# A change to a kernel

A Trainium2 kernel in Tile. Each change is traced through the code before it is run; then its result is given, and at the end why.

## The inputs

From the reference program:

~~~python
D_MODEL = 1024
BATCH = 1
SEQ = 512
DEPTH = 2
PLE_DIM = 256
HEAD_DIM = 64
SB_WIDTH = D_MODEL // 4
SB_HEADS = SB_WIDTH // HEAD_DIM
MLA_WIDTH = D_MODEL // 2
MLA_HEADS = MLA_WIDTH // HEAD_DIM
MLA_NOPE_DIM = 64
MLA_ROPE_DIM = 32
MLA_V_DIM = HEAD_DIM
MLA_Q_RANK = 384
MLA_KV_RANK = 256
CONV_WIDTH = D_MODEL // 4
CONV_K = 3
MIX_WIDTH = SB_WIDTH + MLA_WIDTH + CONV_WIDTH
IN_SIZES = (SB_WIDTH, SB_WIDTH, SB_WIDTH,
            MLA_Q_RANK, MLA_KV_RANK, MLA_ROPE_DIM,
            CONV_WIDTH, CONV_WIDTH, CONV_WIDTH)
IN_WIDTH = sum(IN_SIZES)
D_FF = 2816
Q_BLOCK = 128
ROPE_BASE = 10000.0
EPS = 1e-6
NEG_INF = -1e30
N_HEADS_A = 12
N_KV_A = 4
IDX_HEADS = 8
IDX_DIM = 64
IDX_ROPE_DIM = 32
TOPK_MAX = 256
DIL_PATTERNS = ((128, 1), (512, 4), (2048, 16))
HEADS_PER_DIL = 4
N_MEM_HEADS = 4
MEM_TOKENS = 256
D_FF_2 = ((8 * D_MODEL // 3 + 255) // 256) * 256
BLK = 128
ROPE_THETA = 10000.0
NEG = -1e30
A_IN = sum(A_SIZES)
B_IN = sum(B_SIZES)
def setup_inputs(seed=0):
    out = dict(first_inputs(seed))
    for name, value in second_inputs(seed + 1).items():
        if name != "x":
            out[name + "_2"] = value
    return out
def setup_inputs(seed=0):
    import zlib
    import numpy as np
    out = dict(_drawn_inputs(seed))
    spreads = {}
    factors = {'g_mla_q': 6.565,
     'g_mla_kv': 4.512,
     'g_ple_pre': 3.488,
     'l0_norm_mix_2': 7.922,
     'l0_norm_mem_2': 8.0,
     'l0_norm_ffn_2': 7.766,
     'l1_norm_mix_2': 8.0,
     'l1_norm_mem_2': 22.373,
     'l1_norm_ffn_2': 21.551}
    for name, (base, spread) in spreads.items():
        noise = np.random.default_rng([zlib.crc32(name.encode()), seed]).standard_normal(out[name].shape)
        drawn = base * np.exp(spread * noise) if base else spread * noise
        out[name] = __import__('jax').numpy.asarray(drawn.astype(out[name].dtype))
    for name, factor in factors.items():
        out[name] = (out[name] * factor).astype(out[name].dtype)
    return out
~~~

## The kernel

This version passes the check below. Parts that the changes do not touch are left out, as marked.

~~~python
from contextlib import ExitStack
import concourse.bass as bass
import concourse.tile as tile
from concourse import mybir
import concourse._compat as _compat
def _quiet(msg, *args, **kwargs):
    pass
_compat.warn_once_per_call_stack = _quiet
_compat.log.warn_once_per_call_stack = _quiet
try:
    bass.log.warn_once_per_call_stack = _quiet
except Exception:
# ... lines 13 to 23 left out
FULL = (0, 512)
HALF_A = (0, 256)
HALF_B = (256, 512)
GAINS1 = ["g_ffn1_pre", "g_ffn1_post", "g_mix_pre", "g_mix_post",
          "g_ffn2_pre", "g_ffn2_post", "g_ple_pre", "g_ple_post"]
GAINS2 = ["l0_norm_mix_2", "l0_norm_mem_2", "l0_norm_ffn_2",
          "l1_norm_mix_2", "l1_norm_mem_2", "l1_norm_ffn_2", "final_norm_2"]
def gain_columns():
    cols, n = {}, 0
    for i in range(2):
# ... lines 34 to 36 left out
        cols["g_mla_q", i] = n
        n += 3
        cols["g_mla_kv", i] = n
# ... lines 40 to 46 left out
class Net:
    def __init__(self, tc, t):
        self.tc, self.nc, self.t = tc, tc.nc, t
        nc = tc.nc
        self.T, self.S, self.V, self.G = nc.tensor, nc.scalar, nc.vector, nc.gpsimd
        self.n = 0
        self.stage = "s"
        self.gcol, _ = gain_columns()
    def nm(self, s):
        self.n += 1
        return f"{self.stage}_{s}_{self.n}"
    def tl(self, role, dt=F32):
        pool, tag, bufs = self.roles[role]
        return pool.tile([128, 512], dt, tag=tag, name=self.nm(tag), bufs=bufs)
    def two(self, role):
        return self.tl(role, F32R), self.tl(role, F32R)
    def ps(self, tag):
        return self.pp.tile([128, 512], F32, tag=tag, name=self.nm(tag))
    def small(self, w=4):
        return self.pc.tile([128, w], F32, tag=f"sm{w}", bufs=48, name=self.nm("sm"))
    def g(self, name, i, k):
        c = self.gcol[name, i] + k
        return self.gt[:, c:c + 1]
    def split(self, h, l, src, scale=None, eng=None):
        if scale is None:
            self.S.copy(h, src)
            (eng or self.V).tensor_tensor(l, src, h.bitcast(F32), op=ALU.subtract)
        else:
            self.S.activation(h, src, AF.Copy, scale=scale)
            self.V.scalar_tensor_tensor(l, src, scale, h.bitcast(F32), op0=ALU.mult, op1=ALU.subtract)
    def chunk(self, src, nb, width=128):
        n = nb * width
        raw = self.pw.tile([128, 1024], F32, tag="raw", bufs=self.n_raw, name=self.nm("raw"))
        self.nc.sync.dma_start(raw[:, :n].rearrange("p (b w) -> p b w", w=width), src)
        h = self.pw.tile([128, 1024], F32R, tag="wh", bufs=self.n_w, name=self.nm("wh"))
        l = self.pw.tile([128, 1024], F32R, tag="wl", bufs=self.n_w, name=self.nm("wl"))
        self.S.copy(h[:, :n], raw[:, :n])
        self.w_eng.tensor_tensor(l[:, :n], raw[:, :n], h[:, :n].bitcast(F32), op=ALU.subtract)
        return h, l
    def fm(self, name, m):
        a = self.t[name]
        return self.chunk(a[m], a.shape[2])
    def mm3(self, out, wh, wl, xh, xl, start, stop):
        T = self.T
        T.matmul(out, wh, xh, start=start, stop=False)
        T.matmul(out, wh, xl, start=False, stop=False)
        T.matmul(out, wl, xh, start=False, stop=stop)
    def gemm_tile(self, out, w, X, r=FULL, off=0):
        h, l = w
        n = len(X)
        c0, c1 = r
# ... lines 98 to 108 stand in the diff
                    self.mm3(p[:, :256], h[:, b], l[:, b], X[k][0][:, r[0]:r[1]], X[k][1][:, r[0]:r[1]],
                             k == 0, k == len(X) - 1)
# ... lines 111 to 117 stand in the diff
            if factor is None:
                self.V.tensor_tensor(out[rows, c0:c1], ap[rows, :], by[rows, c0:c1], op=ALU.mult)
            else:
                self.V.scalar_tensor_tensor(out[rows, c0:c1], ap[rows, :], factor, by[rows, c0:c1],
                                            op0=ALU.mult, op1=ALU.mult)
    def gemm_tok(self, out, ws, X, ts, width):
        n = len(X)
        per = 1024 // width
        T = self.T
        for k in range(n):
            h, l = ws[k // per]
            b = slice((k % per) * width, (k % per + 1) * width)
            xh, xl = X[k][0][:, ts], X[k][1][:, ts]
# ... lines 131 to 151 stand in the diff
        if post != 1.0:
            rp = self.small()
            self.V.tensor_scalar(rp[:, :nb], rc[:, :nb], post, None, op0=ALU.mult)
            rc = rp
        if R is not None:
            q = self.ps(tag)
            for b in range(nb):
                self.T.matmul(q[:, b * 128:(b + 1) * 128], rc[:, b:b + 1].to_broadcast([128, 128]),
                              self.ident, start=True, stop=True)
            self.S.copy(R[:, c0:c1], q[:, :c1 - c0])
        return rc
    def new_X(self, n=8):
        return [self.two("X") for _ in range(n)]
    def split_x(self, X, gname, i, r, k):
# ... lines 166 to 179 stand in the diff
        from concourse.masks import make_identity
        self.ident = pc.tile([128, 128], F32, name="ident")
        make_identity(nc, self.ident)
        self.identb = pc.tile([128, 128], BF, name="identb")
        V.tensor_copy(self.identb, self.ident)
        self.ones = pc.tile([128, 1], F32, name="ones")
        V.memset(self.ones, 1.0)
        self.mhalf = pc.tile([128, 4], F32, name="mhalf")
        V.memset(self.mhalf, -0.5)
        _, ng = gain_columns()
        self.gt = pc.tile([128, ng], F32, name="gains")
        nc.scalar.dma_start(self.gt, self.t["gains"])
# ... lines 192 to 196 left out
        G.affine_select(m2, m, pattern=[[-1, 128]], compare_op=ALU.is_ge, fill=-NEG, base=0, channel_multiplier=1)
# ... lines 198 to 200 left out
        G.affine_select(m3, m, pattern=[[-1, 128]], compare_op=ALU.is_gt, fill=NEG, base=0, channel_multiplier=1)
# ... lines 202 to 211 left out
        self.dupr = pc.tile([128, 128], F32, name="dupr")
        V.memset(self.dupr, 0.0)
        for a in (64, 96):
            V.tensor_tensor(self.dupr[:, a:a + 32], self.ident[:, 64:96], self.ident[:, 96:128], op=ALU.add)
# ... lines 216 to 218 left out
    def table(self, pos, c, out, keep_rows=None):
        V = self.V
        col = lambda j: self.cst[:, c + j:c + j + 1]
        ang, n = self.tl("e"), self.tl("e")
        V.tensor_scalar(ang, pos, col(0), None, op0=ALU.mult)
        big = 12582912.0
        V.tensor_scalar(n, ang, 0.15915494309189535, col(1), op0=ALU.mult, op1=ALU.add)
        V.tensor_scalar(n, n, big, big, op0=ALU.add, op1=ALU.subtract)
        c1 = 6.28125
        c2 = 0.0019350051879882812
        c3 = 3.019916050195114e-07
        for cc in (c1, c2, c3):
            V.scalar_tensor_tensor(ang, n, -cc, ang, op0=ALU.mult, op1=ALU.add)
        V.tensor_scalar(ang, ang, col(2), 3.1415925, op0=ALU.add, op1=ALU.min)
        V.tensor_scalar(ang, ang, -3.1415925, None, op0=ALU.max)
        self.S.activation(ang, ang, AF.Sin)
        V.tensor_scalar(out, ang, col(3), None, op0=ALU.mult)
    def pos_rows(self, name):
        pi = self.tl("e", I32)
        src = self.t[name]
        self.nc.scalar.dma_start(pi, src.to_broadcast([128, 512]))
        pf = self.tl("e")
        self.V.tensor_copy(pf, pi)
        return pf
    def ffn_up(self, X, wname, R_fn, hid):
        V, S, G = self.V, self.S, self.G
        nf = 22
        R = None
        def finish(f, pg, pu, r):
            c0, c1 = r
            w = c1 - c0
            t = self.tl("m")
            V.tensor_tensor(t[:, c0:c1], pg[:, :w], R[:, c0:c1], op=ALU.mult)
            S.activation(t[:, c0:c1], t[:, c0:c1], AF.Silu)
            G.tensor_tensor(t[:, c0:c1], t[:, c0:c1], R[:, c0:c1], op=ALU.mult)
            a = self.tl("m")
            V.tensor_tensor(a[:, c0:c1], pu[:, :w], t[:, c0:c1], op=ALU.mult)
            self.split(hid[f][0][:, c0:c1], hid[f][1][:, c0:c1], a[:, c0:c1])
        first = 1
        done = self.gemm_start(wname, 0, 2 * first, X)
        R = R_fn()
        for r, pss in done:
            for f in range(first):
                finish(f, pss[2 * f], pss[2 * f + 1], r)
        for f in range(first, nf):
            pss = []
            for c in (2 * f, 2 * f + 1):
                w = self.fm(wname, c)
                p = self.ps("mm")
                self.gemm_tile(p, w, X)
                pss.append(p)
            finish(f, pss[0], pss[1], FULL)
    def ffn_down(self, hid, wname, consume, halves):
        a = self.t[wname]
        cuts = ((0, 8), (8, 15), (15, 22))
        for m in range(8):
            ws = [self.chunk(a[m, :, k0:k1], k1 - k0) for k0, k1 in cuts]
            for r in ((HALF_A, HALF_B) if halves and m == 7 else (FULL,)):
                p = self.ps("mm")
                c0, c1 = r
                for (k0, k1), (h, l) in zip(cuts, ws):
                    for k in range(k0, k1):
                        b = slice((k - k0) * 128, (k - k0 + 1) * 128)
                        self.mm3(p[:, :c1 - c0], h[:, b], l[:, b], hid[k][0][:, c0:c1], hid[k][1][:, c0:c1],
                                 k == 0, k == 21)
                consume(m, p, r)
    def out_tiles(self, w_fn, Y, order, consume, halves):
        todo = [(m, FULL) for m in range(8)]
        if halves:
            todo[6:] = [(m, r) for r in (HALF_A, HALF_B) for m in (6, 7)]
        ws = {}
        for m, r in todo:
            if m not in ws:
                ws[m] = w_fn(m)
            h, l = ws[m]
            p = self.ps("mm")
            c0, c1 = r
            for j, k in enumerate(order):
                b = slice(k * 128, (k + 1) * 128)
                self.mm3(p[:, :c1 - c0], h[:, b], l[:, b], Y[k][0][:, c0:c1], Y[k][1][:, c0:c1],
# ... lines 299 to 321 stand in the diff
        return X
    def plain_consumer(self, X, gname, i):
        def consume(m, p, r):
            c0, c1 = r
            self.V.tensor_tensor(self.x[m][:, c0:c1], p[:, :c1 - c0], self.x[m][:, c0:c1], op=ALU.add)
            if X is not None:
                self.split_x(X, gname, i, r, m)
        return consume
    def pair(self, role):
        t = self.tl(role, F32R)
        return t[:, 0:256], t[:, 256:512]
    def softmax_rows(self, parts):
        V, S = self.V, self.S
        n = len(parts)
        mn, den, rin = self.small(), self.small(), self.small()
        pss = []
        for j, (w, emit) in enumerate(parts):
            p = self.ps("at")
            emit(p)
            V.tensor_reduce(mn[:, j:j + 1], p[:, :w], axis=AX.X, op=ALU.min)
            pss.append(p)
# ... lines 343 to 347 left out
        for j, (w, _) in enumerate(parts):
            P = self.tl("m")
            S.activation(P[:, :w], pss[j][:, :w], AF.Exp, bias=low, scale=-1.0, accum_out=den[:, j:j + 1])
            out.append(P)
        d = den[:, 0:1]
        if n > 1:
            d = den[:, 2:3]
            V.tensor_tensor(d, den[:, 0:1], den[:, 1:2], op=ALU.add)
        V.reciprocal(rin[:, 0:1], d)
        for j, (w, _) in enumerate(parts):
            S.activation(out[j][:, :w], out[j][:, :w], AF.Copy, scale=rin[:, 0:1])
        return out
    def transpose_split(self, P, nblk, dh, dl):
        p = self.ps("tr")
# ... lines 362 to 364 left out
        self.S.copy(dh, v)
        self.V.tensor_tensor(dl, v, dh.bitcast(F32), op=ALU.subtract)
    def new_pt(self, n):
        return tuple(self.pa.tile([128, n, 256], F32R, tag=f"pt{x}{n}", name=self.nm("pt" + x), bufs=self.n_pt)
                     for x in "hl")
    def y_evac(self, Y, row0, out, src0, order=None):
        h, l = Y[0][row0:row0 + 64, :], Y[1][row0:row0 + 64, :]
        src = out[src0:src0 + 64, :]
        if order is not None:
            h = h.rearrange("p (j r) -> p r j", r=order)
            l = l.rearrange("p (j r) -> p r j", r=order)
            src = src.rearrange("p (r j) -> p r j", r=order)
        self.S.copy(h, src)
        self.V.tensor_tensor(l, src, h.bitcast(F32), op=ALU.subtract)
    def causal_out(self, weights, V, vcol, Y, yrow):
        out = self.ps("out")
# ... lines 381 to 392 left out
    def causal_head(self, q, k, rows, V, vcol, Y, yrow, masks=None):
        r0, r1 = rows
        def weights(i):
            n = (i + 1) * 128
            qs = slice(i * 128, (i + 1) * 128)
            def emit(p):
                T = self.T
                T.matmul(p[:, :n], q[0][r0:r1, qs], k[0][r0:r1, :n], start=True, stop=False)
                T.matmul(p[:, :n], q[0][r0:r1, qs], k[1][r0:r1, :n], start=False, stop=False)
                if masks is None:
                    T.matmul(p[:, i * 128:n], self.identb, self.maskq, start=False, stop=False)
                else:
                    T.matmul(p[:, :n], self.identb, masks[i], start=False, stop=False)
                T.matmul(p[:, :n], q[1][r0:r1, qs], k[0][r0:r1, :n], start=False, stop=True)
# ... lines 407 to 428 stand in the diff
            self.gemm_tile(p[:, :256], self.fm(name + "_k", m), X, (0, 256))
            t = self.tl("m")
            self.V.tensor_tensor(t[:, 0:256], p[:, :256], R[:, 0:256], op=ALU.mult)
            h, l = self.pair("mem")
            self.split(h, l, t[:, 0:256])
            K.append((h, l))
        return K, self.tok_values("mem", name + "_v", X, [rc[:, 0:1], rc[:, 1:2]], 2)
    def mem_head(self, q, K, V, h, Y):
        r0 = (h % 2) * 64
        r1 = r0 + 64
        k = K[h // 2]
        out = self.ps("out")
# ... lines 441 to 455 left out
    def tok_values(self, role, name, X, cols, n_tok, first=0, step=1):
        a = self.t[name]
        ws = [self.chunk(a[first + c], 4, 256) for c in range(2)]
        res = []
        for tok in range(n_tok):
            ts = slice(tok * 128, (tok + 1) * 128) if step == 1 else slice(tok, 512, step)
            p = self.ps("mm")
            self.gemm_tok(p[:, :256], ws, X, ts, 256)
            h, l = self.pair(role)
            self.split(h, l, p[:, :256], cols[tok])
            res.append((h, l))
        return res
    def mix1(self, i, X):
        V, S, G, T = self.V, self.S, self.G, self.T
        w = f"w_in{i}"
        started = self.start_pieces(w, 0, 2, X)
        R, rcol = self.pre_stats("at")
        def proj(m):
            if m < 2:
                return started[m]
            p = self.ps("mm")
            self.gemm_tile(p, self.fm(w, m), X)
            return p
        Y = [None] * 8
        qk = []
        for m in range(4):
            p = proj(m)
            t = self.tl("e")
            self.mul_from(t, p, R, 0.125 if m < 2 else None)
            h, l = self.two("q")
# ... lines 486 to 491 stand in the diff
            r0 = (h % 2) * 64
            r1 = r0 + 64
            qh, ql = qk[h // 2]
            kh, kl = qk[2 + h // 2]
            def weights(i):
                n = (i + 1) * 128
                qs = slice(i * 128, (i + 1) * 128)
                z = self.ps("at")
                T.matmul(z[:, :n], qh[r0:r1, qs], kh[r0:r1, :n], start=True, stop=False)
                T.matmul(z[:, :n], qh[r0:r1, qs], kl[r0:r1, :n], start=False, stop=False)
                T.matmul(z[:, i * 128:n], self.identb, self.maskt, start=False, stop=False)
                T.matmul(z[:, :n], ql[r0:r1, qs], kh[r0:r1, :n], start=False, stop=True)
                w, c = self.tl("m"), self.tl("m")
                S.activation(c[:, :n], z[:, :n], AF.Sigmoid, scale=-1.0)
                S.activation(w[:, :n], z[:, :n], AF.Sigmoid)
                rev = c[:, :n][:, ::-1]
                V.tensor_tensor_scan(rev, rev, self.ones.to_broadcast([128, n]), 1.0, op0=ALU.mult, op1=ALU.mult)
# ... lines 509 to 548 stand in the diff
            V.tensor_tensor(y, pc, R, op=ALU.mult)
            ph = proj(14 + j)
            u = self.tl("e")
            V.tensor_tensor(u, ph, R, op=ALU.mult)
            G.tensor_tensor(u, u, y, op=ALU.mult)
            wc = lambda tap: self.g("w_conv", i, tap * 2 + j)
            S.activation(y, u, AF.Copy, scale=wc(2))
            V.scalar_tensor_tensor(y[:, 1:], u[:, :511], wc(1), y[:, 1:], op0=ALU.mult, op1=ALU.add)
            V.scalar_tensor_tensor(y[:, 2:], u[:, :510], wc(0), y[:, 2:], op0=ALU.mult, op1=ALU.add)
            pb = proj(10 + j)
            V.tensor_tensor(u, pb, R, op=ALU.mult)
# ... lines 560 to 565 stand in the diff
            p = self.ps("mm")
            self.gemm_tok(p, [vw], ckv, slice(tok * 128, (tok + 1) * 128), 512)
            h, l = self.two("q")
            self.split(h, l, p)
            vm.append((h, l))
        kw = self.chunk(self.t[f"w_ukv_k{i}"], 8)
        pk, qw = [None], [None]
        def prepare(h):
            pair, o = divmod(h, 2)
            if o == 0:
                pk[0] = self.ps("mm")
                self.gemm_tile(pk[0], kw, ckv, FULL, pair * 2)
                qw[0] = self.chunk(self.t[f"w_uq{i}"][pair], 6)
            kh, kl = self.two("X")
# ... lines 580 to 587 stand in the diff
            V.tensor_tensor(t, pq, tab, op=ALU.mult)
            qh, ql = self.two("X")
            self.split(qh, ql, t, None, G)
            return (qh, ql), (kh, kl)
        heads = [prepare(h) for h in range(2)]
        for h in range(8):
            if h + 2 < 8:
                heads.append(prepare(h + 2))
            if h % 2 == 0:
                Y[2 + h // 2] = self.two("vs" if h < 4 else "X")
            self.causal_head(*heads[h], (0, 128), vm, h * 64, Y[2 + h // 2], h % 2 * 64)
        return Y
    def rope_tile(self, p, RC, RS, half, role, order=None, scale=None):
        V, T = self.V, self.T
# ... lines 602 to 604 left out
        q = self.ps("mm")
        T.matmul(q, self.perm[half], b, start=True, stop=True)
        V.tensor_tensor(a, q, a, op=ALU.add)
        h, l = self.two(role)
        if order is None:
            self.split(h, l, a, scale)
        else:
            self.split(h.rearrange("p (r j) -> p r j", r=order), l.rearrange("p (r j) -> p r j", r=order),
                       a.rearrange("p (j r) -> p r j", r=order), scale)
        return h, l
    def rope_tables(self, pos, c, R, ones=()):
        C, Sn = self.tl("tb"), self.tl("tb")
        self.table(pos, c, C)
        self.table(pos, c + 4, Sn)
        for a, b in ones:
            self.V.memset(C[a:b, :], 1.0)
        self.G.tensor_tensor(C, C, R, op=ALU.mult)
        self.G.tensor_tensor(Sn, Sn, R, op=ALU.mult)
        return C, Sn
    def mem_queries(self, p, R):
        t = self.tl("e")
        self.mul_from(t, p, R, -0.125)
        h, l = self.two("q")
        self.split(h, l, t, None, self.G)
        return h, l
    def mix2a(self, X, mem):
        V, S, G, T = self.V, self.S, self.G, self.T
        started = self.start_pieces("l0_w_in", 0, 2, X)
        R, rcol = self.pre_stats("at")
        IC, IS = self.rope_tables(self.pos_rows("positions_2"), 4, R, ones=((32, 64), (96, 128)))
        def proj(m):
            if m < 2:
                return started[m]
            p = self.ps("mm")
            self.gemm_tile(p, self.fm("l0_w_in", m), X)
            return p
        p = proj(0)
        a, b = self.tl("e"), self.tl("e")
        self.mul_from(a, p, IC, rows=slice(0, 64))
        self.mul_from(a, p, R, rows=slice(64, 128))
        self.mul_from(b, p, IS)
        q2 = self.ps("mm")
        T.matmul(q2, self.perm[16], b, start=True, stop=True)
        b2 = self.tl("e")
        V.tensor_tensor(b2[0:64, :], q2[0:64, :], a[0:64, :], op=ALU.add)
        q3 = self.ps("mm")
        T.matmul(q3, self.dupk[0:64, :], b2[0:64, :], start=True, stop=True)
        ki = self.two("k")
        self.split(ki[0], ki[1], q3)
        wi = self.pa.tile([128, 4, 8], F32, tag="wi", name=self.nm("wi"), bufs=1)
        pw = self.ps("mm")
# ... lines 656 to 660 left out
        qi = [self.rope_tile(proj(1 + m), IC, IS, 16, "q") for m in range(4)]
        sel = self.pa.tile([128, 1280], BF, tag="selm", name=self.nm("selm"), bufs=1)
        masks = [sel[:, c:c + n] for c, n in ((0, 128), (128, 256), (384, 384), (768, 512))]
        V.tensor_copy(masks[0], self.maskq)
        for i in (3, 2, 1):
# ... lines 666 to 668 left out
            for h in range(8):
                r0 = (h % 2) * 64
                r1 = r0 + 64
                p = self.ps("at")
# ... lines 673 to 675 left out
                S.activation(t[:, :n], p[:, :n], AF.Relu)
# ... lines 677 to 679 left out
                else:
                    V.scalar_tensor_tensor(sc[:, :n], t[:, :n], wcol, sc[:, :n], op0=ALU.mult, op1=ALU.add)
            G.affine_select(sc[:, i * 128:n], sc[:, i * 128:n], pattern=[[-1, 128]], compare_op=ALU.is_ge, fill=NEG,
                            base=0, channel_multiplier=1)
            for _ in range(16):
# ... lines 685 to 689 left out
        for m in range(2):
            Y[6 + m] = self.two("y")
            qm = self.mem_queries(proj(13 + m), R)
            for s in range(2):
                self.mem_head(qm, mem[0], mem[1], 2 * m + s, Y[6 + m])
        RC, RS = self.rope_tables(self.pos_rows("positions_2"), 12, R)
        vs = self.tok_values("v", "l0_w_inv", X, rcol, 4)
        ks, qt = [None, None], []
        for m in range(6):
            if m % 3 == 0:
                ks[m // 3] = self.rope_tile(proj(5 + m // 3), RC, RS, 32, "k")
            qt.append(self.rope_tile(proj(7 + m), RC, RS, 32, "q", None, -0.125))
        for m in range(6):
            Y[m] = self.two("X")
# ... lines 704 to 707 left out
    def mix2b(self, X, mem):
        V, S, G, T = self.V, self.S, self.G, self.T
        started = self.start_pieces("l1_w_in", 12, 2, X)
        R, rcol = self.pre_stats("at")
        rcls = self.class_columns()
        bands = []
        for r in range(4):
            f, f2 = self.tl("e"), self.tl("e")
            V.memset(f, 0.0)
            G.affine_select(f2, f, pattern=[[-1, 512]], compare_op=ALU.is_ge, fill=-NEG, base=r,
                            channel_multiplier=4)
            G.affine_select(f, f2, pattern=[[1, 512]], compare_op=ALU.is_ge, fill=-NEG, base=128 - r,
                            channel_multiplier=-4)
            b = self.pa.tile([128, 512], BF, tag="selm", name=self.nm("band"), bufs=4)
            V.tensor_copy(b, f)
            bands.append(b)
        f = self.tl("e")
        self.nc.scalar.dma_start(f[:, 0:128], self.t["mask16"])
        m16 = self.pa.tile([128, 128], BF, tag="m16", name=self.nm("m16"), bufs=1)
        V.tensor_copy(m16, f[:, 0:128])
        def proj(m):
            if m >= 12:
                return started[m - 12]
            p = self.ps("mm")
            self.gemm_tile(p, self.fm("l1_w_in", m), X)
            return p
        Y = [None] * 4
        for m in range(2):
            Y[2 + m] = self.two("y")
            qm = self.mem_queries(proj(12 + m), R)
            for s in range(2):
                self.mem_head(qm, mem[0], mem[1], 2 * m + s, Y[2 + m])
        RC, RS = self.rope_tables(self.pos_rows("positions_2"), 12, R)
        vs = [self.tok_values("v", "l1_w_inv", X, rcol if g == 0 else rcls, 4, 2 * g, 1 if g == 0 else 4)
              for g in range(3)]
        for m in range(2):
            Y[m] = self.two("y")
            k3, qg = [], []
            for g in range(3):
                k3.append(self.rope_tile(proj(4 * g + 2 + m), RC, RS, 32, "k", None if g == 0 else 4))
                qg.append(self.rope_tile(proj(4 * g + m), RC, RS, 32, "q", 4, -0.125))
            for s in range(2):
                r0, r1 = s * 64, s * 64 + 64
                out = self.ps("out")
# ... lines 752 to 775 left out
                    for j in range(4):
                        v = vs[0][j]
                        self.mm3(o, v[0][:, c], v[1][:, c], pth[:, j, :], ptl[:, j, :], j == 0, False)
                    for g in (1, 2):
                        for r in (2 * hf, 2 * hf + 1):
                            d = slice((r % 2) * 128, (r % 2 + 1) * 128)
                            v = vs[g][r]
                            self.mm3(o[:, d], v[0][:, c], v[1][:, c], pth[:, 3 + g, d], ptl[:, 3 + g, d],
                                     False, g == 2 and r == 2 * hf + 1)
                self.y_evac(Y[m], r0, out, r0, 4)
        return Y
# ... lines 787 to 793 stand in the diff
        return [rc[:, r:r + 1] for r in range(4)]
    def psum(self, stack, mm, other, tag):
        pool = stack.enter_context(self.tc.tile_pool(name=self.nm("psum"), bufs=1, space=PS, reuse_waits="tile"))
        return PsumPool(pool, {"mm": mm, tag: other})
    def ffn_phase(self, X, wname, i, post, nxt):
        self.stage = f"{wname}_{i}"
        self.w_eng = self.V
# ... lines 801 to 813 stand in the diff
    def attn_pools(self, st, banks, roles, n_pt, mem_blocks=2):
        self.pp = PsumPool(st.enter_context(self.tc.tile_pool(name=self.nm("psum"), bufs=1, space=PS,
                                                              reuse_waits="tile")), banks)
        self.pa = st.enter_context(self.tc.tile_pool(name=self.nm("att"), bufs=1, reuse_waits="tile"))
# ... lines 818 to 824 stand in the diff
        S, V, G = self.S, self.V, self.G
        with ExitStack() as top:
            self.pc = top.enter_context(tc.tile_pool(name="const", bufs=1))
            self.pw = top.enter_context(tc.tile_pool(name="w", bufs=1))
            self.px = top.enter_context(tc.tile_pool(name="x", bufs=1))
            self.n_raw, self.n_w = 2, 3
            self.base_roles = {"X": (self.px, "X", 16), "m": (self.px, "m", 10)}
            self.roles = self.base_roles
            self.x = [self.px.tile([128, 512], F32, name=f"x{k}") for k in range(8)]
            with tc.tile_pool(name="setup", bufs=1, reuse_waits="tile") as tmp:
                self.setup(tmp)
            for k in range(8):
                nc.sync.dma_start(self.x[k], self.t["x"][k])
            X = self.new_X()
            for r in (HALF_A, HALF_B):
                for k in range(8):
                    self.split_x(X, "g_ffn1_pre", 0, r, k)
            for i in range(2):
                X = self.ffn_phase(X, f"ffn1{i}", i, "g_ffn1_post", "g_mix_pre")
                self.stage = f"mix{i}"
# ... lines 845 to 853 stand in the diff
                self.stage = f"l{l}mix"
                with ExitStack() as st:
                    if l == 0:
                        self.attn_pools(st, BANKS, dict(e=5, k=4, tb=2, v=4, mem=4, q=12, memx="q", sc=2, y=4), 2)
                    else:
                        self.attn_pools(st, BANKS, dict(v=12, memx="v", k=6, mem="k", q=6, e=4, y=8, tb="m"), 2, 6)
                    mem = self.mem_kv(f"l{l}_mem", f"l{l}_norm_mem_2")
                    Y = (self.mix2a if l == 0 else self.mix2b)(X, mem)
                    X2 = self.new_X()
                    order = (6, 7, 0, 1, 2, 3, 4, 5) if l == 0 else (2, 3, 0, 1)
                    self.out_tiles(lambda m: self.fm(f"l{l}_w_out", m), Y, order,
                                   self.plain_consumer(X2, f"l{l}_norm_ffn_2", 0), False)
                    X = X2
# ... lines 867 to 872 stand in the diff
                                           op0=ALU.mult, op1=ALU.mult)
                    nc.sync.dma_start(self.t["out"][k * 128:(k + 1) * 128, :], self.x[k])
    def ple_phase(self, X, i, nxt):
        nc, V, S, G = self.nc, self.V, self.S, self.G
        self.stage = f"ple{i}"
        self.w_eng = self.V
# ... lines 879 to 884 stand in the diff
                nc.sync.dma_start(raw, self.t["p"][i, k])
                h, l = pa.tile([128, 512], F32R, name=self.nm("ph")), pa.tile([128, 512], F32R, name=self.nm("pl"))
                self.split(h, l, raw)
                P.append((h, l))
            pr = []
            for c in range(2):
                w = self.chunk(self.t[f"ple_proj{i}"][c], 8)
                for m in range(4):
                    p = self.ps("mm")
                    self.gemm_tile(p, w, P, FULL, m * 2)
                    t = pa.tile([128, 512], F32, name=self.nm("pr"))
# ... lines 896 to 902 stand in the diff
                V.tensor_tensor(t[:, c0:c1], p[:, :c1 - c0], R[:, c0:c1], op=ALU.mult)
                S.activation(t[:, c0:c1], t[:, c0:c1], AF.Sigmoid)
                if len(yg) <= m:
# ... lines 906 to 912 stand in the diff
            for r, pss in done:
                for m in range(2):
                    finish(m, pss[m], r)
            for m in range(2, 8):
                w = self.fm(f"ple_gate{i}", m)
                for r in ((HALF_A, HALF_B) if m == 7 else (FULL,)):
# ... lines 919 to 925 stand in the diff
        self.pool, self.bufs = pool, bufs
    def tile(self, shape, dt, tag, name):
        return self.pool.tile(shape, dt, tag=tag, name=name, bufs=self.bufs[tag])
def _fm(w):
    import numpy as np
    k, m = w.shape
    if m % 128:
        w = np.concatenate([w, np.zeros((k, 128 - m % 128), w.dtype)], axis=1)
    return w.reshape(k // 128, 128, -1, 128).transpose(2, 1, 0, 3)
def _tok(w):
    return w.reshape(2, 4, 128, 256).transpose(0, 2, 1, 3)
def _group(a, n):
# ... lines 938 to 942 left out
def _layout(t):
# ... lines 944 to 948 left out
    d["positions"] = t["positions"]
# ... lines 950 to 995 left out
    for (name, i), c in cols.items():
# ... lines 997 to 1025 left out
def kernel(**inputs):
# ... lines 1027 to 1029 left out
    t = {k: np.asarray(v) for k, v in inputs.items()}
    arrays = {f"in_{k}_dram": np.ascontiguousarray(v) for k, v in _layout(t).items()}
    nc = bacc.Bacc("TRN2", target_bir_lowering=False, num_devices=1)
    aps = {}
    for k, a in arrays.items():
# ... lines 1035 to 1040 left out
~~~

## The check

Each version is built for the chip and then run in the instruction-level simulator with its race detector on. The run must end, and the outputs must be finite and agree with the reference within bounds. A version can fail by a data race, a semaphore race, a deadlock, NaN or inf, wrong values, a read of memory that it has not written, or a refusal by the build. The simulator fills memory that was never written with NaN and refuses most reads of bytes that still belong to an earlier tile. Tile gives a tile its slot at its first write; tiles of one tag take their slots in the order in which the code first writes them, while other ready work may be reordered; a deadlock over slots is found when the kernel is built. The race detector takes semaphore waits and drains, with what follows from them, as order. Queue order serves between TensorE's matmuls and transposes, except in the row-tile case below; on another engine it does not order a compute instruction's write after an earlier compute instruction's read, whatever the distance. It also counts as data races, when nothing orders them, two engines on one PSUM bank and 32-partition quadrant, reads included; two matmuls from different row tiles of one tiling mode into one bank and quadrant; and two Pool instructions in which different Q7 cores both read or both write the same 16 partitions, the cores being counted from each operand's start partition. A wait on an engine's compute instruction covers its earlier compute instructions. Most reads of SBUF or PSUM bytes last written under another tensor's name are refused, padding included.

## Change 1, to the kernel above

~~~diff
--- before.py
+++ after.py
@@ -98,11 +98,11 @@
         for k in range(n):
             b = slice((off + k) * 128, (off + k + 1) * 128)
             self.mm3(out, h[:, b], l[:, b], X[k][0][:, c0:c1], X[k][1][:, c0:c1], k == 0, k == n - 1)
-    def gemm_start(self, name, m0, n, X):
+    def gemm_start(self, name, m0, n, X, tags=("mm", "mm")):
         ws = [self.fm(name, m0 + c) for c in range(n)]
         done = []
-        for r in (HALF_A, HALF_B):
-            pss = [self.ps("mm") for _ in ws]
+        for r, tag in zip((HALF_A, HALF_B), tags):
+            pss = [self.ps(tag) for _ in ws]
             for k in range(len(X)):
                 b = slice(k * 128, (k + 1) * 128)
                 for p, (h, l) in zip(pss, ws):
@@ -111,7 +111,7 @@
             done.append((r, pss))
         return done
     def start_pieces(self, name, m0, n, X):
-        done = self.gemm_start(name, m0, n, X)
+        done = self.gemm_start(name, m0, n, X, ("mm", "tr"))
         return [[(r[0], r[1], pss[c][:, :256]) for r, pss in done] for c in range(n)]
     def mul_from(self, out, p, by, factor=None, rows=slice(0, 128)):
         for c0, c1, ap in (p if isinstance(p, list) else [(0, 512, p)]):
@@ -131,21 +131,24 @@
             T.matmul(out, xh, h[:, b], start=k == 0, stop=False)
             T.matmul(out, xh, l[:, b], start=False, stop=False)
             T.matmul(out, xl, h[:, b], start=False, stop=k == n - 1)
-    def square_into(self, acc, src, first, r=FULL, eng=None):
+    def square_into(self, accs, j, src, r=FULL, fast=False):
         c0, c1 = r
-        if first:
-            self.S.activation(acc[:, c0:c1], src, AF.Square)
+        n = len(accs)
+        acc = accs[j % n][:, c0:c1]
+        if j < n:
+            self.S.activation(acc, src, AF.Square)
         else:
-            sq = self.tl("m")
-            self.S.activation(sq[:, c0:c1], src, AF.Square)
-            (eng or self.G).tensor_tensor(acc[:, c0:c1], acc[:, c0:c1], sq[:, c0:c1], op=ALU.add)
-    def rstd(self, acc, R, r, dim, tag, post=1.0):
+            sq = self.tl("sq")[:, c0:c1]
+            self.S.activation(sq, src, AF.Square)
+            (self.V if fast or (n > 1 and j % 2) else self.G).tensor_tensor(acc, acc, sq, op=ALU.add)
+    def rstd(self, accs, R, r, dim, tag, post=1.0):
         c0, c1 = r
         nb = (c1 - c0) // 128
         p = self.ps(tag)
         for b in range(nb):
-            self.T.matmul(p[:, b:b + 1], acc[:, c0 + b * 128:c0 + (b + 1) * 128], self.ones[:, 0:1],
-                          start=True, stop=True)
+            for j, acc in enumerate(accs):
+                self.T.matmul(p[:, b:b + 1], acc[:, c0 + b * 128:c0 + (b + 1) * 128], self.ones[:, 0:1],
+                              start=j == 0, stop=j == len(accs) - 1)
         v, rc = self.small(), self.small()
         self.V.tensor_scalar(v[:, :nb], p[:, :nb], 1.0 / dim, EPS, op0=ALU.mult, op1=ALU.add)
         self.G.tensor_tensor(rc[:, :nb], v[:, :nb], self.mhalf[:, :nb], op=ALU.pow)
@@ -166,14 +169,14 @@
         c0, c1 = r
         self.split(X[k][0][:, c0:c1], X[k][1][:, c0:c1], self.x[k][:, c0:c1], self.g(gname, i, k))
     def pre_stats(self, tag, ranges=(HALF_A, HALF_B)):
-        acc, R = self.tl("m"), self.tl("m")
+        accs, R = [self.tl("m"), self.tl("m")], self.tl("m")
         cols = []
         for r in ranges:
             for k in range(8):
-                self.square_into(acc, self.x[k][:, r[0]:r[1]], k == 0, r)
-            rc = self.rstd(acc, R, r, 1024, tag)
+                self.square_into(accs, k, self.x[k][:, r[0]:r[1]], r)
+            rc = self.rstd(accs, R, r, 1024, tag)
             cols += [rc[:, b:b + 1] for b in range((r[1] - r[0]) // 128)]
-        self.acc = acc
+        self.accs = accs
         return R, cols
     def setup(self, tmp):
         nc, V, G, pc = self.nc, self.V, self.G, self.pc
@@ -299,23 +302,23 @@
                          j == 0, j == len(order) - 1)
             consume(m, p, r)
     def post_consumer(self, gname, i, role):
-        yg, acc = [], self.tl("m")
+        yg, accs = [], [self.tl("m")]
         def consume(m, p, r):
             c0, c1 = r
             w = c1 - c0
             if len(yg) <= m:
                 yg.append(self.tl(role))
             self.S.activation(yg[m][:, c0:c1], p[:, :w], AF.Copy, scale=self.g(gname, i, m))
-            self.square_into(acc, p[:, :w], m == 0, r, self.V if m == 7 else None)
-        return yg, acc, consume
-    def post_update(self, yg, acc, post, gname, i, tag):
+            self.square_into(accs, m, p[:, :w], r, m >= 6)
+        return yg, accs, consume
+    def post_update(self, yg, accs, post, gname, i, tag):
         X = self.new_X()
         R = self.tl("m")
         for r in (HALF_A, HALF_B):
             c0, c1 = r
-            self.rstd(acc, R, r, 1024, tag, post)
+            self.rstd(accs, R, r, 1024, tag, post)
             for k in range(8):
-                t = self.tl("m")
+                t = self.tl("t")
                 self.V.tensor_tensor(t[:, c0:c1], yg[k][:, c0:c1], R[:, c0:c1], op=ALU.mult)
                 self.G.tensor_tensor(self.x[k][:, c0:c1], self.x[k][:, c0:c1], t[:, c0:c1], op=ALU.add)
                 self.split_x(X, gname, i, r, k)
@@ -407,22 +410,23 @@
             return self.softmax_rows([(n, emit)])[0]
         self.causal_out(weights, V, vcol, Y, yrow)
     def mem_kv(self, name, gname):
-        acc = self.tl("m")
+        accs = [self.tl("m"), self.tl("m")]
         X = []
         for k in range(8):
             m = self.tl("m")
             m, sq = m[:, 0:256], m[:, 256:512]
             self.nc.sync.dma_start(m, self.t["mem_2"][k])
-            if k == 0:
-                self.S.activation(acc[:, 0:256], m, AF.Square)
+            acc = accs[k % 2][:, 0:256]
+            if k < 2:
+                self.S.activation(acc, m, AF.Square)
             else:
                 self.S.activation(sq, m, AF.Square)
-                self.G.tensor_tensor(acc[:, 0:256], acc[:, 0:256], sq, op=ALU.add)
+                (self.V if k % 2 else self.G).tensor_tensor(acc, acc, sq, op=ALU.add)
             h, l = self.pair("memx")
             self.split(h, l, m, self.g(gname, 0, k))
             X.append((h, l))
         R = self.tl("m")
-        rc = self.rstd(acc, R, (0, 256), 1024, "at")
+        rc = self.rstd(accs, R, (0, 256), 1024, "at")
         K = []
         for m in range(2):
             p = self.ps("mm")
@@ -486,6 +490,40 @@
             self.split(h, l, t, None, G)
             qk.append((h, l))
         vs = self.tok_values("vs", f"w_inv{i}", X, rcol, 4)
+        pos = self.pos_rows("positions")
+        tab = self.tl("c")
+        self.table(pos, 0, tab)
+        V.memset(tab[0:64, :], 1.0)
+        def latent(m0, n, gname):
+            cs, accs = [], [self.tl("m"), self.tl("m")]
+            for j in range(n):
+                p = proj(m0 + j)
+                c = self.tl("e")
+                V.tensor_tensor(c, p, R, op=ALU.mult)
+                self.square_into(accs, j, c)
+                cs.append(c)
+            Rc = self.tl("m")
+            self.rstd(accs, Rc, FULL, 128 * n, "at")
+            out = []
+            for j in range(n):
+                G.tensor_tensor(cs[j], cs[j], Rc, op=ALU.mult)
+                h, l = self.two("c")
+                self.split(h, l, cs[j], self.g(gname, i, j))
+                out.append((h, l))
+            return out
+        cq = latent(4, 3, "g_mla_q")
+        ckv = latent(7, 2, "g_mla_kv")
+        p = proj(9)
+        t = self.tl("e")
+        V.tensor_tensor(t, p, R, op=ALU.mult)
+        V.tensor_tensor(t, t, tab, op=ALU.mult)
+        p2 = self.ps("mm")
+        T.matmul(p2, self.dupr, t, start=True, stop=True)
+        kr = self.tl("c", F32R)
+        krh, krl = kr[64:128, :], kr[0:64, :]
+        S.copy(krh, p2[64:128, :])
+        V.tensor_tensor(krl, p2[64:128, :], krh.bitcast(F32), op=ALU.subtract)
+        V.tensor_scalar(tab, tab, -(96.0 ** -0.5), None, op0=ALU.mult)
         for h in range(4):
             if h % 2 == 0:
                 Y[h // 2] = self.two("y")
@@ -509,40 +547,6 @@
                 V.tensor_tensor(w[:, :n - 1], w[:, :n - 1], c[:, 1:n], op=ALU.mult)
                 return w
             self.causal_out(weights, vs, h * 64, Y[h // 2], r0)
-        pos = self.pos_rows("positions")
-        tab = self.tl("c")
-        self.table(pos, 0, tab)
-        V.memset(tab[0:64, :], 1.0)
-        def latent(m0, n, gname):
-            cs, acc = [], self.tl("m")
-            for j in range(n):
-                p = proj(m0 + j)
-                c = self.tl("e")
-                V.tensor_tensor(c, p, R, op=ALU.mult)
-                self.square_into(acc, c, j == 0)
-                cs.append(c)
-            Rc = self.tl("m")
-            self.rstd(acc, Rc, FULL, 128 * n, "at")
-            out = []
-            for j in range(n):
-                G.tensor_tensor(cs[j], cs[j], Rc, op=ALU.mult)
-                h, l = self.two("c")
-                self.split(h, l, cs[j], self.g(gname, i, j))
-                out.append((h, l))
-            return out
-        cq = latent(4, 3, "g_mla_q")
-        ckv = latent(7, 2, "g_mla_kv")
-        p = proj(9)
-        t = self.tl("e")
-        V.tensor_tensor(t, p, R, op=ALU.mult)
-        V.tensor_tensor(t, t, tab, op=ALU.mult)
-        p2 = self.ps("mm")
-        T.matmul(p2, self.dupr, t, start=True, stop=True)
-        kr = self.tl("c", F32R)
-        krh, krl = kr[64:128, :], kr[0:64, :]
-        S.copy(krh, p2[64:128, :])
-        V.tensor_tensor(krl, p2[64:128, :], krh.bitcast(F32), op=ALU.subtract)
-        V.tensor_scalar(tab, tab, -(96.0 ** -0.5), None, op0=ALU.mult)
         for j in range(2):
             pc = proj(12 + j)
             y = self.tl("e")
@@ -560,6 +564,7 @@
             G.tensor_tensor(y, y, u, op=ALU.mult)
             Y[6 + j] = self.two("y")
             self.split(Y[6 + j][0], Y[6 + j][1], y)
+        self.w_eng = V
         vw = self.chunk(self.t[f"w_ukv_v{i}"], 2, 512)
         vm = []
         for tok in range(4):
@@ -580,8 +585,8 @@
             src = pk[0][o * 64:o * 64 + 64, :]
             S.copy(kh[0:64, :], src)
             V.tensor_tensor(kl[0:64, :], src, kh[0:64, :].bitcast(F32), op=ALU.subtract)
-            G.tensor_copy(kh[64:128, :], krh.bitcast(F32))
-            G.tensor_copy(kl[64:128, :], krl.bitcast(F32))
+            V.tensor_copy(kh[64:128, :], krh.bitcast(F32))
+            V.tensor_copy(kl[64:128, :], krl.bitcast(F32))
             pq = self.ps("mm")
             self.gemm_tile(pq, qw[0], cq, FULL, o * 3)
             t = self.tl("e")
@@ -787,7 +792,8 @@
     def class_columns(self):
         p = self.ps("at")
         for r in range(4):
-            self.T.matmul(p[:, r:r + 1], self.acc[:, r:512:4], self.ones[:, 0:1], start=True, stop=True)
+            for j in range(2):
+                self.T.matmul(p[:, r:r + 1], self.accs[j][:, r:512:4], self.ones[:, 0:1], start=j == 0, stop=j == 1)
         v, rc = self.small(), self.small()
         self.V.tensor_scalar(v, p[:, :4], 1.0 / 1024, EPS, op0=ALU.mult, op1=ALU.add)
         self.G.tensor_tensor(rc, v, self.mhalf, op=ALU.pow)
@@ -801,13 +807,14 @@
         with ExitStack() as st:
             self.pp = self.psum(st, 6, 2, "st")
             ph = st.enter_context(self.tc.tile_pool(name=self.nm("hid"), bufs=1, reuse_waits="tile"))
+            self.roles = dict(self.base_roles, sq=(ph, "sq", 2), t=(ph, "t", 4))
             hid = [(ph.tile([128, 512], F32R, name=self.nm("hh")), ph.tile([128, 512], F32R, name=self.nm("hl")))
                    for _ in range(22)]
             self.ffn_up(X, f"{wname}_gu", lambda: self.pre_stats("st")[0], hid)
             if post is not None:
-                yg, acc, consume = self.post_consumer(post, i, "m")
+                yg, accs, consume = self.post_consumer(post, i, "m")
                 self.ffn_down(hid, f"{wname}_dn", consume, True)
-                return self.post_update(yg, acc, 0.5, nxt, i, "st")
+                return self.post_update(yg, accs, 0.5, nxt, i, "st")
             X2 = self.new_X() if nxt is not None else None
             self.ffn_down(hid, f"{wname}_dn", self.plain_consumer(X2, nxt, 0), False)
             return X2
@@ -818,7 +825,7 @@
         self.n_pt, self.mem_blocks = n_pt, mem_blocks
         self.w_eng = self.G
         self.roles = dict(self.base_roles)
-        for role, n in roles.items():
+        for role, n in dict(roles, sq="m", t="m").items():
             self.roles[role] = self.roles[n] if isinstance(n, str) else (self.pa, role, n)
     def run(self):
         tc, nc = self.tc, self.nc
@@ -845,9 +852,10 @@
                 with ExitStack() as st:
                     self.attn_pools(st, BANKS, dict(e=5, y=8, q=8, vs=4, c=12), 2)
                     Y = self.mix1(i, X)
-                    yg, acc, consume = self.post_consumer("g_mix_post", i, "q")
+                    self.w_eng = self.G
+                    yg, accs, consume = self.post_consumer("g_mix_post", i, "q")
                     self.out_tiles(lambda m: self.fm(f"w_out{i}", m), Y, (6, 7, 0, 1, 2, 3, 4, 5), consume, True)
-                    X = self.post_update(yg, acc, 1.0, "g_ffn2_pre", i, "at")
+                    X = self.post_update(yg, accs, 1.0, "g_ffn2_pre", i, "at")
                 X = self.ffn_phase(X, f"ffn2{i}", i, "g_ffn2_post", "g_ple_pre")
                 X = self.ple_phase(X, i, ("g_ffn1_pre", 1) if i == 0 else ("l0_norm_mix_2", 0))
             for l in range(2):
@@ -867,6 +875,7 @@
                 X = self.ffn_phase(X, f"l{l}", 0, None, "l1_norm_mix_2" if l == 0 else None)
             with ExitStack() as st:
                 self.pp = self.psum(st, 6, 2, "st")
+                self.roles = dict(self.base_roles, sq=self.base_roles["m"])
                 R, _ = self.pre_stats("st", [FULL])
                 for k in range(8):
                     V.scalar_tensor_tensor(self.x[k], self.x[k], self.g("final_norm_2", 0, k), R,
@@ -879,6 +888,7 @@
         with ExitStack() as st:
             self.pp = self.psum(st, 6, 2, "st")
             pa = st.enter_context(self.tc.tile_pool(name=self.nm("ple"), bufs=1, reuse_waits="tile"))
+            self.roles = dict(self.base_roles, sq=(pa, "sq", 3), t=(pa, "t", 4))
             P = []
             for k in range(2):
                 raw = pa.tile([128, 512], F32, name=self.nm("p"))
@@ -896,7 +906,7 @@
                     S.copy(t, p)
                     pr.append(t)
             R = None
-            yg, acc = [], self.tl("m")
+            yg, accs = [], [self.tl("m")]
             def finish(m, p, r):
                 c0, c1 = r
                 t = self.tl("m")
@@ -906,7 +916,7 @@
                     yg.append(pa.tile([128, 512], F32, name=self.nm("yg")))
                 e = pr[m]
                 G.tensor_tensor(e[:, c0:c1], t[:, c0:c1], e[:, c0:c1], op=ALU.mult)
-                self.square_into(acc, e[:, c0:c1], m == 0, r, V if m == 7 else None)
+                self.square_into(accs, m, e[:, c0:c1], r, m >= 6)
                 S.activation(yg[m][:, c0:c1], e[:, c0:c1], AF.Copy, scale=self.g("g_ple_post", i, m))
             done = self.gemm_start(f"ple_gate{i}", 0, 2, X)
             R = self.pre_stats("st")[0]
@@ -919,7 +929,7 @@
                     p = self.ps("mm")
                     self.gemm_tile(p[:, :r[1] - r[0]], w, X, r)
                     finish(m, p, r)
-            return self.post_update(yg, acc, 1.0, nxt[0], nxt[1], "st")
+            return self.post_update(yg, accs, 1.0, nxt[0], nxt[1], "st")
 BANKS = {"mm": 3, "at": 2, "tr": 2, "out": 1}
 class PsumPool:
     def __init__(self, pool, bufs):
~~~

### Trace

1. Hunks in diff order.
- `gemm_start` takes `tags`; HALF_B pieces may use another PSUM tag. `start_pieces` passes `("mm", "tr")`.
- `square_into` and `rstd` take a list of accumulators; squares go to role `sq`.
- `pre_stats` uses two accumulators plus R in `m`, and sets `self.accs`.
- `post_consumer` and `post_update` use one accumulator, V for m >= 6, and role `t`.
- `mem_kv` uses two accumulators, alternating V and G.
- `mix1`: the positions, latent and kr block moves before the four heads; `w_eng = V` from `vw` on; the kr copies move from G to V.
- `class_columns` sums two accumulators.
- `ffn_phase` and `ple_phase` add `sq` and `t` tags; `attn_pools` aliases both to `m`; the final block aliases `sq`.
- `run` restores `w_eng = G` after `mix1`.

2. Does the `tr` tag hold two started pieces in all three callers? BANKS gives mm 3, tr 2, at 2, out 1, all [128, 512] F32. HALF_A takes two mm tiles and HALF_B takes two tr tiles. The old code put four tiles into three mm banks; now two mm are taken and one stays free. R comes through `at`, so the evacuating `mul_from` depends on neither tag.
- In `mix1` both pieces are consumed at m = 0 and 1 of the qk loop, before any transpose.
- In `mix2a` `proj(0)` and then `proj(1)` inside `qi` come before the printed transposes; between them stand `q2`, `q3` and `pw`, all mm.

3. `mix2b` is the harder caller. `mem_queries(proj(12))` reads piece 0 and frees one tr bank. Then two `mem_head` calls run while piece 1 of HALF_B still holds the other. `transpose_split` takes one `self.ps("tr")`, and `self.S.copy(dh, v)` and the subtract evacuate it, so one bank can circulate. The pieces are the first two tr tiles in code order, so no later tile stands in front of them. Piece 1's reader needs an `e` slot (4 buffers; the band tiles end in `tensor_copy(b, f)`) and a `q` pair (6 buffers, two held). Neither waits for a transpose. No cycle arises, even with the reader left in its late position. The inner lines of `mem_head` are left out; the printed helper keeps no tr tile past its two reads.

4. Accumulator coverage. In `pre_stats`, for each half, k = 0 and 1 write `accs[0]` and `accs[1]` by Square; k = 2 adds to `accs[0]` on G, k = 3 to `accs[1]` on V, and k = 7 to `accs[1]`. Both halves of both tiles are written, so `self.accs[j][:, r:512:4]` in `class_columns` reads written bytes. In `latent` with n = 3, j = 2 adds to `accs[0]`; with n = 2 each is written once. `mem_kv` writes columns 0 to 256 of both, and `rstd` reads (0, 256). The single-accumulator users write at m = 0 in each range: FULL in ffn and `out_tiles`, both halves in ple's `done`. The m = 6 and 7 half adds fall inside that.

5. Does the two-matmul sum in `rstd` lose a partial? For b = 0: j = 0 start, j = 1 stop; then b = 1 starts. The PSUM page of the Trainium skill says that a starting matmul clears the written bits of the whole bank and quadrants but not the data. Column 0 is complete by then, so it keeps its sum. `class_columns` nests r outside j in the same way. The sum over both tiles is the full one, and 1/dim is unchanged.

6. Slots of `m` (10).
- Attention `pre_stats`: two accs, R and rotating squares.
- Latent: R, two accs, sq, Rc; five.
- - `mix2b`: RC and RS stay, with R ending in `rope_tables` and the accumulators ending in `class_columns`.
- ffn `post_update`: eight yg, one acc, one R make exactly ten, and t now lives in its own tag. At m = 7 of `ffn_down` yg 8 plus acc make nine, with sq outside. R's first write can take the tenth slot while acc is live.
The attention `post_update` has yg in `q` (8), where the eight vm tiles end with the heads; t in `m` is easy.

7. Slots of the moved block. `c` has 12: tab 1, cq 6, ckv 4, kr 1, total 12, none needing an earlier release. `e` has 5: pi, pf, ang, n; then three cs; then two cs; then t. None is held across the heads. `q` keeps qk's eight tiles until the heads finish, and vm follows them as before. `vs` has four pair tiles; Y's use of it in MLA comes after. `y` has 4 + 4 = 8. The head loop reads only qk, vs and ones, and the later code reads cq, ckv, krh, krl and tab under the same names, all written earlier. `pos` is still read by `table` after its writer.

8. Space in ffn: `hid` gains 2 + 4 tiles, so (44 + 6) × 2048 = 102400 bytes. The outer pools have w 8 + 12 + 12 KiB, and x with 8 + 16 + 10 tiles of 2 KiB: 32768 + 69632 = 102400. The sum is 204800 plus const, under about 208 KiB, leaving about 8,000, with parts of const left out. A comparison settles it: `mix2b` under the same outer pools holds v 12, k 6, q 6, e 4, y 8 = 36 tiles, 73728 bytes; four bands 4096; m16 256; and two buffers each of pth and ptl with six blocks of 1 KiB, 24576. That is 102656, more than the new ffn pool, and that phase was built already. ple has 2 + 4 + 8 + 8 + 3 + 4 = 29 tiles, far below.

9. Roles. `dict(roles, sq="m", t="m")` puts the aliases last, and `m` is in base_roles, so lookups resolve. ffn and ple replace `self.roles` before any `tl("sq")`; the final block does so too. Its `pre_stats` needs only `m` and `sq`. `post_update` runs inside the `with` of each phase, so `t` belongs to an open pool.

10. Engines. `V.tensor_copy(kh[64:128, :], krh.bitcast(F32))` and the kl copy have one SBUF input each; kl goes from partitions 0 to 64 to 64 to 128. The VectorE page ties its hang to an instruction with two SBUF inputs in different quadrants, which this is not. The values were rounded when written as F32R, and the outputs are F32R tiles. `w_eng = V` subtracts SBUF operands starting at partition 0. The fast adds on V are SBUF fp32. `square_into` on G never touches PSUM: acc and sq are SBUF, while the PSUM source goes to S only.

11. Weight slots: `wh` 3. `vw` ends after vm; kw stays, with qw one at a time beside it, so the move to V changes no slot. V must also evacuate PSUM for the heads, but each chunk needs only its DMA and S copy, so no loop forms.

12. Weighing: no printed line shows a fault. The riskiest new access is HALF_B of piece 1 in a tr bank across the first `mem_head` calls of `mix2b`; it closes because `transpose_split` evacuates its single tile and `mem_queries` has no dependence on a transpose. The forecast is that the version passes.

Verdict before the run: it passes the check (chance of passing: 87 in 100).

### Result

The version passed the check.

## Why change 1 passed

A near version deadlocked:

~~~text
DeadlockException: Deadlock detected!
Tile ffn10_0_m_405_2612 (needed by I-2613, InstActivation from kernel.py::141) is waiting for a slot of tag 'm' of pool 'x' (bufs=10); all of that tag's slots are held by ffn10_0_m_310_1897, ffn10_0_m_311_1898, ffn10_0_m_322_1984, ffn10_0_m_333_2072, ffn10_0_m_344_2160, ffn10_0_m_356_2250, ffn10_0_m_368_2340, ffn10_0_m_380_2430, ffn10_0_m_392_2520, ffn10_0_m_404_2610.
Tile mix0_wh_501_3056 (needed by I-3058, InstTensorCopy from kernel.py::83) is waiting for a slot of tag 'wh' of pool 'w' (bufs=3); all of that tag's slots are held by mix0_wh_454_2823, mix0_wh_457_2829, mix0_wh_494_3019.
[cut]
~~~

From that version to this one (the hunks that bear on the fault; 4 others are left out):

~~~diff
--- before.py
+++ after.py
@@ -134,11 +134,12 @@
     def square_into(self, accs, j, src, r=FULL, fast=False):
         c0, c1 = r
-        acc = accs[j % 2][:, c0:c1]
-        if j < 2:
+        n = len(accs)
+        acc = accs[j % n][:, c0:c1]
+        if j < n:
             self.S.activation(acc, src, AF.Square)
         else:
-            sq = self.tl("m")[:, c0:c1]
+            sq = self.tl("sq")[:, c0:c1]
             self.S.activation(sq, src, AF.Square)
-            (self.V if fast or j % 2 else self.G).tensor_tensor(acc, acc, sq, op=ALU.add)
+            (self.V if fast or (n > 1 and j % 2) else self.G).tensor_tensor(acc, acc, sq, op=ALU.add)
     def rstd(self, accs, R, r, dim, tag, post=1.0):
         c0, c1 = r
@@ -302,5 +303,5 @@
             consume(m, p, r)
     def post_consumer(self, gname, i, role):
-        yg, accs = [], [self.tl("m"), self.tl("m")]
+        yg, accs = [], [self.tl("m")]
         def consume(m, p, r):
             c0, c1 = r
@@ -318,5 +319,5 @@
             self.rstd(accs, R, r, 1024, tag, post)
             for k in range(8):
-                t = self.tl("m")
+                t = self.tl("t")
                 self.V.tensor_tensor(t[:, c0:c1], yg[k][:, c0:c1], R[:, c0:c1], op=ALU.mult)
                 self.G.tensor_tensor(self.x[k][:, c0:c1], self.x[k][:, c0:c1], t[:, c0:c1], op=ALU.add)
@@ -807,4 +808,5 @@
             self.pp = self.psum(st, 6, 2, "st")
             ph = st.enter_context(self.tc.tile_pool(name=self.nm("hid"), bufs=1, reuse_waits="tile"))
+            self.roles = dict(self.base_roles, sq=(ph, "sq", 2), t=(ph, "t", 4))
             hid = [(ph.tile([128, 512], F32R, name=self.nm("hh")), ph.tile([128, 512], F32R, name=self.nm("hl")))
                    for _ in range(22)]
~~~

The tightest place is tag `m` (10 slots) of pool `x` in the feed-forward phase. `post_consumer` is called there with role "m", and all eight `yg` tiles live until `post_update` reads them.

The near version opened it with `yg, accs = [], [self.tl("m"), self.tl("m")]` and drew `sq = self.tl("m")[:, c0:c1]`. By m = 7 that is two accumulators and eight `yg`, ten in all. The message lists ten holders, `ffn10_0_m_310_1897` to `ffn10_0_m_404_2610`, and the waiter `ffn10_0_m_405_2612` is needed by an InstActivation at `kernel.py::141`, which by the hunk's line numbers is the Square into `sq`. Nothing frees a slot: the accumulators wait for that square, and `yg` waits for `post_update`. The `wh` line of mix0 is likely a knock-on; the message is cut.

Here `[self.tl("m")]` gives one accumulator, so m = 7 holds nine. `sq=(ph, "sq", 2)` takes the squares out of `m`, and R gets the tenth slot. `t=(ph, "t", 4)` keeps the update's temporaries out as well. Index `j % n` and test `j < n` keep the single tile correct.

The message shows the ten slots held, and the checker's description gives a tile its slot at its first write; that the slot is kept until the tile's last reader fits both, though neither states it. The near version gave no program.

On a chip. No chip run of this version is shown, and a pass in the simulator leaves that open.

The trace in hindsight. The forecast was right. Step 6 decided it: eight `yg`, one acc and one R make ten, and at m = 7 nine with `sq` outside, which recounts correctly. Step 7 says that the head loop reads only qk, vs and ones; the printed lines also read `self.identb` and `self.maskt`, constants that the change does not touch, so nothing turns on it. Step 12 ranked the `tr` bank in `mix2b` as the riskiest access, but the near run broke on `m`, the place step 6 had closed. The pass settles the doubts over `tr` slots, the space in `hid`, and the weight slots of step 11. Steps 3 and 8 rest partly on left-out lines: the inside of `mem_head`, parts of the constants, and the calls that size the `pt` tiles.

To carry over. When a change adds a long-lived accumulator to a tag that also holds outputs kept until a later phase, count that tag's live tiles at the last loop trip, with the scratch tile and the next phase's first tile included.
